# A change to a kernel

A Trainium2 kernel in Tile for eight cores. Each change is traced through the code before it is run; then its result is given, and at the end why.

## The inputs

From the reference program:

~~~python
D_MODEL = 1024
BATCH = 1
SEQ = 256
DEPTH = 2
GRID_W = 64
HEAD_DIM = 64
RMS_EPS = 1e-6
NEG_INF = -1e30
Q_BLOCK = 128
A_HEADS = 4
NA_ROWS_MAX = 8
NA_COLS = 16
B_HEADS = 4
DILATED_BRANCHES = ((128, 1), (512, 4), (2048, 16))
C_HEADS = 8
C_KV_HEADS = 2
ROPE_THETA = 10000.0
A_W = A_HEADS * HEAD_DIM
B_W = B_HEADS * HEAD_DIM
C_W = C_HEADS * HEAD_DIM
C_KV_W = C_KV_HEADS * HEAD_DIM
MIX_W = A_W + B_W + C_W
IN_SPLITS = (A_W, A_W, A_W, B_W, B_W, B_W, C_W, C_KV_W, C_KV_W)
IN_COLS = sum(IN_SPLITS)
N_GROUPS = 4
EXPERTS_PER_GROUP = 8
N_EXPERTS = N_GROUPS * EXPERTS_PER_GROUP
TOP_K_IN_GROUP = 2
D_EXPERT = 512
MOE_BLOCK = 256
kernel_name = "hybrid_na_dilated_gqa_hiermoe_encoder"
_drawn_inputs = setup_float32
def setup_float32(seed: int = 0) -> dict:
    key = jax.random.key(0)
    ks = jax.random.split(key, 16)
    f32 = jnp.float32
    nrm = jax.random.normal
    return {
        "x": nrm(ks[0], (BATCH, SEQ, D_MODEL), f32),
        "norm1_g": 1.0 + 0.05 * nrm(ks[1], (DEPTH, D_MODEL), f32),
        "w_in": nrm(ks[2], (DEPTH, D_MODEL, IN_COLS), f32) * D_MODEL ** -0.5,
        "qk_norm_g": 1.0 + 0.05 * nrm(ks[3], (DEPTH, 3, 2, HEAD_DIM), f32),
        "na_rpb": 0.1 * nrm(ks[4], (DEPTH, A_HEADS, 2 * NA_ROWS_MAX - 1, 2 * NA_COLS - 1), f32),
        "mix_norm_g": 1.0 + 0.05 * nrm(ks[5], (DEPTH, MIX_W), f32),
        "w_out": nrm(ks[6], (DEPTH, MIX_W, D_MODEL), f32) * MIX_W ** -0.5,
        "norm2_g": 1.0 + 0.05 * nrm(ks[7], (DEPTH, D_MODEL), f32),
        "w_router_group": nrm(ks[8], (DEPTH, D_MODEL, N_GROUPS), f32) * D_MODEL ** -0.5,
        "b_router_group": 0.01 * nrm(ks[9], (DEPTH, N_GROUPS), f32),
        "w_router_expert": nrm(ks[10], (DEPTH, D_MODEL, N_EXPERTS), f32) * D_MODEL ** -0.5,
        "b_router_expert": 0.01 * nrm(ks[11], (DEPTH, N_EXPERTS), f32),
        "w_gate": nrm(ks[12], (DEPTH, N_EXPERTS, D_MODEL, D_EXPERT), f32) * D_MODEL ** -0.5,
        "w_up": nrm(ks[13], (DEPTH, N_EXPERTS, D_MODEL, D_EXPERT), f32) * D_MODEL ** -0.5,
        "w_down": nrm(ks[14], (DEPTH, N_EXPERTS, D_EXPERT, D_MODEL), f32) * D_EXPERT ** -0.5,
    }
def setup_float32(seed=0):
    import zlib
    import numpy as np
    out = dict(_drawn_inputs(seed))
    spreads = {}
    factors = {'b_router_group': 5.938, 'b_router_expert': 3.823}
    for name, (base, spread) in spreads.items():
        noise = np.random.default_rng([zlib.crc32(name.encode()), seed]).standard_normal(out[name].shape)
        drawn = base * np.exp(spread * noise) if base else spread * noise
        out[name] = jnp.asarray(drawn.astype(out[name].dtype))
    for name, factor in factors.items():
        out[name] = (out[name] * factor).astype(out[name].dtype)
    return out
def setup_inputs():
    return {k: jnp.asarray(v).astype(jnp.bfloat16) for k, v in setup_float32(0).items()}
~~~

## The kernel

This version passes the check below. Parts that the changes do not touch are left out, as marked.

~~~python
import contextlib
import ml_dtypes
import numpy as np
import concourse.bass as bass
import concourse.tile as tile
from concourse import mybir
BF = mybir.dt.bfloat16
F32 = mybir.dt.float32
I32 = mybir.dt.int32
U32 = mybir.dt.uint32
ALU = mybir.AluOpType
ACT = mybir.ActivationFunctionType
X = mybir.AxisListType.X
ALLC = ("core_a", "core_b", "hbm")
GROUPS = [list(range(8))]
EPS = 1e-6
CAP = 64
def input_shard_spec():
    return {
        "x": (None, None, ALLC),
        "norm1_g": (None, ALLC),
        "norm2_g": (None, ALLC),
        "w_out": (None, None, ALLC),
        "w_router_group": (None, ALLC, None),
        "w_router_expert": (None, ALLC, None),
        "w_gate": (None, ALLC, None, None),
        "w_up": (None, ALLC, None, None),
        "w_down": (None, ALLC, None, None),
    }
def _pack(cols, dt):
    off, out, o = {}, [], 0
    for k, v in cols.items():
        off[k] = (o, v.shape[1])
        o += v.shape[1]
        out.append(np.broadcast_to(v, (128, v.shape[1])))
    return np.concatenate(out, 1).astype(dt), off
def _const_f32():
    p = np.arange(128)
    cols = {}
# ... lines 40 to 44 left out
    for j in range(2):
        t = 128 * j + p
        for ax, pos in enumerate((t // 64, t % 64)):
# ... lines 48 to 50 left out
            sin[:, j, ax, 1] = np.sin(ang)
    cols["cos"] = cos.reshape(128, 128)
    cols["sin"] = sin.reshape(128, 128)
    return _pack(cols, np.float32)
def _const_bf():
    p = np.arange(128)
    cols = {}
    cols["ident"] = np.eye(128)
    cols["tri"] = (p[:, None] < p[None, :]).astype(np.float32)
    cols["ones"] = np.ones((128, 128))
    cols["iota"] = np.arange(256.0)[None]
    return _pack(cols, ml_dtypes.bfloat16)
def _core_tables():
    p = np.arange(128)
    keys = np.arange(256)
    tabs = np.zeros((8, 128, 2, 512), np.float32)
    for core in range(8):
        for j in range(2):
            q = 128 * j + p
            if core < 4:
                c = q % 64
                st = np.clip(c - 8, 0, 48)
                kc = keys % 64
                ok = (kc[None] >= st[:, None]) & (kc[None] < st[:, None] + 16)
                b = np.where(ok, 0.0, -1e30)
            else:
                h = core - 4
                slope = 2.0 ** (-8.0 * (h + 1) / 4)
                d = np.abs(q[:, None] - keys[None])
                cnt = (d <= 64).astype(int) + ((d % 4 == 0) & (d <= 256)) + ((d % 16 == 0) & (d <= 1024))
                b = np.where(cnt > 0, -slope * d + np.log(np.maximum(cnt, 1)), -1e30)
            hi = b.astype(ml_dtypes.bfloat16).astype(np.float64)
            lo = np.where(b < -1e29, 0.0, b - hi)
            tabs[core, :, 0, j * 256:(j + 1) * 256] = hi
            tabs[core, :, 1, j * 256:(j + 1) * 256] = lo
    flip = np.zeros((8, 128, 128), np.float32)
    for core in range(4):
        for hh in range(2):
            for u in range(64):
                flip[core, 64 * hh + 63 - u, 64 * hh + u] = 1.0
    full = np.concatenate([tabs.reshape(8, 128, 1024), flip], 2).astype(ml_dtypes.bfloat16)
    iot = np.zeros((8, 128, 8), np.uint32)
    for core in range(8):
        iot[core, :, 0:4] = np.arange(4) + 4 * core
        iot[core, :, 4:8] = np.arange(4)
    return full, iot
def kernel(tc, ins, outs):
# ... lines 98 to 107 left out
    with contextlib.ExitStack() as ctx:
        const = ctx.enter_context(tc.sbuf_pool(name="const", bufs=1))
        wexp = ctx.enter_context(tc.sbuf_pool(name="wexp", bufs=5))
        wattn = ctx.enter_context(tc.sbuf_pool(name="wattn", bufs=2))
        ex = ctx.enter_context(tc.sbuf_pool(name="ex", bufs=1))
        sb = ctx.enter_context(tc.sbuf_pool(name="sb", bufs=1))
        sm = ctx.enter_context(tc.sbuf_pool(name="sm", bufs=1))
        psm = ctx.enter_context(tc.psum_pool(name="psm", bufs=4))
        psg = ctx.enter_context(tc.psum_pool(name="psg", bufs=2))
        pst = ctx.enter_context(tc.psum_pool(name="pst", bufs=2))
        def mmt(shape, dt=F32, name="mmt"):
            return psm.tile(shape, dt, tag="mm", name=name)
        def tt(shape, dt=F32, name="tt"):
            return pst.tile(shape, dt, tag="t", name=name)
        cf = const.tile([128, cf_np.shape[1]], F32, name="cf")
        cb = const.tile([128, cb_np.shape[1]], BF, name="cb")
        def CF(k):
            o, n = cf_off[k]
            return cf[:, o:o + n]
        def CB(k):
            o, n = cb_off[k]
            return cb[:, o:o + n]
        ident = CB("ident")
        xin = const.tile([128, 2, 128], BF, name="xin")
        nc.sync.dma_start(out=xin[:], in_=ins["x"][0].rearrange("(j p) c -> p j c", p=128))
        gnb = const.tile([128, 4], BF, name="gnb")
# ... lines 134 to 136 left out
        depth = 4
        def small(out, in_):
            small_q.append((out, in_))
        def flush(n=99):
            for o, i_ in small_q[:n]:
                nc.sync.dma_start(out=o, in_=i_)
            del small_q[:n]
        def bulk(out, in_):
            i = nc.sync.dma_start(out=out, in_=in_)
            if len(bulk_q) >= depth:
                tc.add_manual_dep(i.ins, bulk_q[-depth].ins.name,
                                  mybir.DependencyInfo(mybir.DependencyClass.Sync, mybir.DependencyReason.DATA), reason="pace")
            bulk_q.append(i)
            flush(1)
        win_t, wout_t, gqk_t, rp_t, wr_t, rb_t, g2_t = [], [], [], [], [], [], []
        def load_win(l):
            win = wattn.tile([128, 8, 384], BF, name="win", bufs=1)
            w = ins["w_in"][l].rearrange("(k p) n -> p k n", p=128)
            ab = (pid // 4) * 768 + (pid % 4) * 64
            starts = [ab, pid * 64 + 1536, ab + 256, (pid // 4) * 64 + 2048, ab + 512, (pid // 4) * 64 + 2176]
            for i, s in enumerate(starts):
                bulk(win[:, :, 64 * i:64 * i + 64], w[:, :, bass.ds(s, 64)])
            win_t.append(win)
        def load_small(l):
            gq = wattn.tile([128, 4, 64], BF, name="gq")
# ... lines 162 to 165 left out
            rp = wattn.tile([128, 2, 256], BF, name="rp")
# ... lines 167 to 172 left out
        def load_small2(l):
            wrb = wattn.tile([128, 36], BF, name="wrb")
# ... lines 175 to 177 left out
            rbb = wattn.tile([128, 40], BF, name="rbb")
# ... lines 179 to 182 left out
            g2 = wattn.tile([128, 128], BF, name="g2")
            small(g2[:], ins["norm2_g"][l:l + 1, :].broadcast_to([128, 128]))
            g2_t.append(g2)
        def load_wout(l):
            wo = wattn.tile([128, 8, 128], BF, name="wo")
            for s in range(2):
                bulk(wo[64 * s:64 * s + 64, :, :], ins["w_out"][l, 512 * s:512 * s + 512, :].rearrange("(r d) n -> d r n", d=64))
            wout_t.append(wo)
        wts = [[], []]
        def load_expert(l, e):
            wg = wexp.tile([128, 8, 512], BF, name="wg")
            wu = wexp.tile([128, 8, 512], BF, name="wu")
            wd = wexp.tile([128, 4, 1024], BF, name="wd")
            for src, dst in ((ins["w_gate"], wg), (ins["w_up"], wu), (ins["w_down"], wd)):
                kk = dst.shape[1]
                v = src[l, e].rearrange("(k p) n -> p k n", p=128)
                for hh in range(4):
                    ks = slice(hh * kk // 4, (hh + 1) * kk // 4)
                    bulk(dst[:, ks, :], v[:, ks, :])
            wts[l].append((wg, wu, wd))
        tab = const.tile([128, 1152], BF, name="tab")
        flip = tab[:, 1024:1152]
        iot = const.tile([128, 8], U32, name="iot")
        mg = const.tile([128, 2], BF, name="mg")
# ... lines 207 to 225 left out
        onec = const.tile([128, 1], F32, name="onec")
        nc.vector.memset(onec[:], 1.0 / 1024)
        blk = const.tile([128, 2], F32, name="blk")
# ... lines 229 to 231 left out
        nhalf = const.tile([128, 8], F32, name="nhalf")
        nc.vector.memset(nhalf[:], -0.5)
        gn = const.tile([128, 4], F32, name="gn")
        mgf = const.tile([128, 2], F32, name="mgf")
        hTall = ex.tile([128, 8, 256], BF, name="hTall")
        OTall = ex.tile([128, 8, 256], BF, name="OTall")
        h2all = ex.tile([128, 8, 256], BF, name="h2all")
        yrc = ex.tile([128, 8, 256], BF, name="yrc")
        lga = [ex.tile([128, 8, 82], F32, name="lga")] * 2
        s1a = [ex.tile([128, 8, 2], F32, name=f"s1a{l}") for l in range(2)]
        s2a = [ex.tile([128, 8, 4], F32, name=f"s2a{l}") for l in range(2)]
        oall = [hTall[:, 4 * j:4 * j + 4, :].rearrange("p a (b c) -> p (a b) c", b=2) for j in range(2)]
        shared = [hTall, OTall, h2all, yrc, lga[0], *s1a, *s2a]
        AG = "R p f -> S p R f"
        x2 = sb.tile([128, 2, 128], F32, name="x2")
        nc.gpsimd.tensor_copy(x2[:], xin[:])
        with tc.collective(replica_groups=GROUPS, shared_outs=[t[:] for t in shared], sems=16) as cc:
            sems = cc.sems
            def send(dst, src, sem):
                cc.remote_dma_broadcast_einops(dst, src, remote_sem=sem, repeat=AG)
            def recv(dst, sem):
                cc.wait_inc(sem, 16, acquire=[dst])
            def rsqrt(v, shape, name, bufs=1):
                r = sm.tile(shape, F32, name=name, bufs=bufs)
                n = int(np.prod(shape[1:]))
                nh = nhalf[:, 0:n]
                if len(shape) == 3:
                    nh = nh.rearrange("p (a b) -> p a b", a=shape[1])
                nc.gpsimd.tensor_tensor(r[:], v[:], nh, ALU.pow)
                return r
            x1T = None
            for l in range(2):
                S = sems[7 * l:7 * l + 7]
                xgT = sb.tile([128, 256], BF, name="xgT")
                xT = sb.tile([128, 256], F32, name="xT")
# ... lines 267 to 284 left out
                sq1 = sb.tile([128, 256], F32, name="sq1")
# ... lines 286 to 289 left out
                ss1 = sm.tile([128, 2], F32, name="ss1")
                nc.vector.tensor_copy(ss1[:], pss[:])
                send(s1a[l][:], ss1[:], S[1])
                if l == 1:
# ... lines 294 to 296 left out
                    x2 = sb.tile([128, 2, 128], F32, name="x2")
                    nc.scalar.copy(x2[:], ptx[:])
                gq = gqk_t[l]
                gcos = sb.tile([128, 2, 2, 64], F32, name="gcos")
                gsin = sb.tile([128, 2, 2, 64], F32, name="gsin")
                gs = sb.tile([128, 4, 64], F32, name="gs")
# ... lines 303 to 315 left out
                v1 = sm.tile([128, 2], F32, name="v1")
                nc.vector.tensor_reduce(v1[:], s1a[l][:].rearrange("p r j -> p j r"), X, ALU.add)
                nc.vector.tensor_scalar(v1[:], v1[:], EPS, None, ALU.add)
                ev1 = sm.tile([128, 2], F32, name="ev1")
                nc.vector.tensor_scalar(ev1[:], v1[:], EPS, None, ALU.mult)
                r1 = rsqrt(v1, [128, 2], "r1")
                qkT = sb.tile([128, 2, 2, 128], BF, name="qkT")
                V = sb.tile([128, 2, 128], BF, name="V")
                for j in range(2):
# ... lines 325 to 328 left out
                    sq = sm.tile([128, 4, 64], F32, name="sqp", tag="s1k", bufs=4)
                    nc.scalar.activation(sq[:].rearrange("p a b -> p (a b)"), pp[:, 0:256], ACT.Square)
                    ss4 = sm.tile([128, 4], F32, name="ss4", bufs=2)
                    nc.vector.tensor_reduce(ss4[:], sq[:], X, ALU.add)
                    r4v = sm.tile([128, 4], F32, name="r4v", bufs=2)
# ... lines 334 to 336 left out
                    un = sm.tile([128, 2, 2, 64], F32, name="un", tag="s1k", bufs=4)
                    nc.vector.tensor_tensor(un[:, :, 0, :], ppv[:, :, 0, :], gs[:, 0:4:2, :], ALU.mult)
                    ca = sm.tile([128, 2, 64], F32, name="ca", bufs=2)
                    nc.vector.tensor_tensor(ca[:], ppv[:, :, 1, :], gcos[:, j], ALU.mult)
                    cs = sm.tile([128, 2, 64], F32, name="cs", bufs=2)
# ... lines 342 to 347 left out
                    qk = sm.tile([128, 4, 64], BF, name="qk", bufs=2)
                    nc.vector.tensor_tensor(qk[:], un[:].rearrange("p q s d -> p (q s) d"),
                                            r4[:].unsqueeze(2).broadcast_to([128, 4, 64]), ALU.mult)
                    nc.scalar.activation(V[:, j, :], pp[:, 256:384], ACT.Copy, scale=r1[:, j:j + 1])
                    pq = tt([128, 2, 128], BF, name="pq")
                    for i in range(2):
                        nc.tensor.transpose(pq[:, i, :], qk[:].rearrange("p a b -> p (a b)")[:, 128 * i:128 * i + 128], ident)
                    nc.vector.tensor_copy(qkT[:, :, j, :], pq[:])
                if l == 0:
                    nc.gpsimd.tensor_copy(mgf[:], mg[:])
                sca = [psg.tile([128, 256], F32, name=f"scA{j}", tag="gu") for j in range(2)]
                scc = mmt([128, 512], name="scC")
                sc = [sca[0][:], sca[1][:], scc[:, 0:256], scc[:, 256:512]]
                for j in range(2):
                    nc.tensor.matmul(sc[j], lhsT=ident, rhs=tab[:, 256 * j:256 * j + 256], start=True, stop=False)
                    nc.tensor.matmul(sc[j], lhsT=flip, rhs=rp_t[l][:, j, :], start=False, stop=False)
                    nc.tensor.matmul(sc[j], lhsT=ident, rhs=tab[:, 512 + 256 * j:768 + 256 * j], start=False, stop=False)
                for s in range(2):
                    for j in range(2):
                        nc.tensor.matmul(sc[2 * s + j], lhsT=qkT[64 * s:64 * s + 64, 0, j, :],
                                         rhs=qkT[64 * s:64 * s + 64, 1].rearrange("p a b -> p (a b)"), start=(s == 1), stop=True)
                nm = sm.tile([128, 4], F32, name="nm")
                lsum = sm.tile([128, 4], F32, name="lsum")
                rl = sm.tile([128, 4], F32, name="rl")
                P = sb.tile([128, 4, 256], BF, name="P")
                PT = sb.tile([128, 2, 2, 2, 128], BF, name="PT")
                op = mmt([128, 256], name="op")
                for s in range(2):
                    for j in range(2):
                        i = 2 * s + j
                        nc.vector.tensor_reduce(nm[:, i:i + 1], sc[i], X, ALU.max, negate=True)
                        nc.scalar.activation(P[:, i, :], sc[i], ACT.Exp, bias=nm[:, i:i + 1],
                                             accum_out=lsum[:, i:i + 1])
                for s in range(2):
                    ptp = tt([128, 2, 2, 128], BF, name="ptp")
                    for j in range(2):
                        i = 2 * s + j
# ... lines 385 to 396 left out
                OT = sb.tile([128, 256], BF, name="OT")
                nc.vector.tensor_scalar(OT[:], op[:], mgf[:, l:l + 1], None, ALU.mult)
                sqo = sb.tile([128, 256], F32, name="sq1")
# ... lines 400 to 404 left out
                sso = sm.tile([128, 4], F32, name="sso")
# ... lines 406 to 409 left out
                gv_ = sm.tile([128, 2, 3], F32, name="gv")
# ... lines 411 to 425 left out
                x1 = sb.tile([128, 2, 128], F32, name="x1")
                ta = sm.tile([128, 2, 128], F32, name="ta", tag="s1k", bufs=4)
                tb = sm.tile([128, 2, 128], F32, name="tb", tag="s1k", bufs=4)
                h2u = sb.tile([128, 2, 128], BF, name="h2u")
                lgp = sm.tile([128, 2, 41], F32, name="lgp")
                junk = sm.tile([128, 128], F32, name="junk")
# ... lines 432 to 435 left out
                tcc = sm.tile([128, 2, 128], F32, name="tcc", tag="s1k", bufs=4)
# ... lines 437 to 445 left out
                x1T = sb.tile([128, 256], F32, name="x1T")
# ... lines 447 to 449 left out
                wrg = sm.tile([128, 40], F32, name="wrg")
# ... lines 451 to 460 left out
                if l == 0:
                    x1gT = sb.tile([128, 256], F32, name="x1gT")
# ... lines 463 to 466 left out
                v2 = sm.tile([128, 2], F32, name="v2")
                nc.vector.tensor_reduce(v2[:], lgv[:, :, 40, :], X, ALU.add)
                nc.vector.tensor_scalar(v2[:], v2[:], 1.0 / 1024, EPS, ALU.mult, ALU.add)
                r2 = rsqrt(v2, [128, 2], "r2")
                lgs = sm.tile([128, 2, 40], F32, name="lgs")
                nc.vector.tensor_reduce(lgs[:], lgv[:, :, 0:40, :], X, ALU.add)
                h2n = sb.tile([128, 2, 8, 128], BF, name="h2n")
                for j in range(2):
                    nc.scalar.activation(h2n[:, j], h2all[:, :, 128 * j:128 * j + 128], ACT.Copy, scale=r2[:, j:j + 1])
                lg = sm.tile([128, 2, 40], F32, name="lg")
                for j in range(2):
                    nc.vector.scalar_tensor_tensor(lg[:, j], lgs[:, j, 0:40], r2[:, j:j + 1], rb_t[l][:], ALU.mult, ALU.add)
                g8v = sm.tile([128, 2, 8], F32, name="g8v")
                g8i = sm.tile([128, 2, 8], U32, name="g8i")
                for j in range(2):
                    nc.vector.max(g8v[:, j], lg[:, j, 0:8])
                for j in range(2):
                    nc.vector.max_index(g8i[:, j], g8v[:, j], lg[:, j, 0:8])
                pen = sm.tile([128, 2, 4], F32, name="pen")
                nc.vector.tensor_tensor(pen[:], iot[:, 4:8].unsqueeze(1).broadcast_to([128, 2, 4]),
                                        g8i[:, :, 0:1].broadcast_to([128, 2, 4]), ALU.not_equal)
                em = sm.tile([128, 2, 4, 8], F32, name="em")
# ... lines 489 to 491 left out
                e8v = sm.tile([128, 2, 8], F32, name="e8v")
                e8i = sm.tile([128, 2, 8], U32, name="e8i")
# ... lines 494 to 497 left out
                eq = sm.tile([128, 2, 2, 4], F32, name="eq")
                nc.vector.tensor_tensor(eq[:], iot[:, 0:4].unsqueeze(1).unsqueeze(1).broadcast_to([128, 2, 2, 4]),
                                        e8i[:, :, 0:2].unsqueeze(3).broadcast_to([128, 2, 2, 4]), ALU.is_equal)
                M = sm.tile([128, 2, 4], BF, name="M")
                nc.vector.tensor_tensor(M[:], eq[:, :, 0], eq[:, :, 1], ALU.add)
                Mn = sm.tile([128, 2, 4], BF, name="Mn")
                nc.vector.tensor_scalar(Mn[:], M[:], 1.0, 1024.0, ALU.subtract, ALU.mult)
                pr = tt([128, 3, 4], name="pr")
                nc.tensor.matmul(pr[:, 0], lhsT=CB("tri"), rhs=M[:, 0], start=True, stop=False)
                nc.tensor.matmul(pr[:, 0], lhsT=ident, rhs=Mn[:, 0], start=False, stop=True)
                nc.tensor.matmul(pr[:, 1], lhsT=CB("tri"), rhs=M[:, 1], start=True, stop=False)
                nc.tensor.matmul(pr[:, 1], lhsT=CB("ones"), rhs=M[:, 0], start=False, stop=False)
                nc.tensor.matmul(pr[:, 1], lhsT=ident, rhs=Mn[:, 1], start=False, stop=True)
                for j in range(2):
                    nc.tensor.matmul(pr[:, 2], lhsT=CB("ones"), rhs=M[:, j], start=(j == 0), stop=(j == 1))
                rk = sb.tile([128, 3, 4], F32, name="rk")
                nc.vector.tensor_copy(rk[:], pr[:])
                cnt = sb.tile([128, 5], I32, name="cnt")
                def onehot(dst, es, b):
                    n = len(range(4)[es])
                    nc.vector.tensor_tensor(dst, CB("iota")[:, 64 * b:64 * b + 64].unsqueeze(1).unsqueeze(1).broadcast_to([128, 2, n, 64]),
                                            rk[:, 0:2, es].unsqueeze(3).broadcast_to([128, 2, n, 64]), ALU.is_equal)
                O1 = sb.tile([128, 2, 4, 64], BF, name="O1")
                for hf in range(2):
                    es = slice(2 * hf, 2 * hf + 2)
                    onehot(O1[:, :, es, :], es, 0)
                ngm = sm.tile([128, 2], F32, name="ngm")
                nc.gpsimd.tensor_scalar(ngm[:], g8v[:, :, 0], -1.0, None, ALU.mult)
                gex = sm.tile([128, 2, 4], F32, name="gex")
                gsum = sm.tile([128, 2], F32, name="gsum")
                for j in range(2):
                    nc.scalar.activation(gex[:, j], lg[:, j, 0:4], ACT.Exp, bias=ngm[:, j:j + 1], accum_out=gsum[:, j:j + 1])
                dl = sm.tile([128, 2], F32, name="dl")
                nc.gpsimd.tensor_tensor(dl[:], e8v[:, :, 1], e8v[:, :, 0], ALU.subtract)
                ed = sm.tile([128, 2], F32, name="ed")
                nc.scalar.activation(ed[:], dl[:], ACT.Exp)
                den = sm.tile([128, 2], F32, name="den")
                nc.vector.scalar_tensor_tensor(den[:], ed[:], 1.0, gsum[:], ALU.add, ALU.mult)
                nc.vector.tensor_scalar(den[:], den[:], 2.0, None, ALU.mult)
                ww = sm.tile([128, 2, 2], F32, name="ww")
                nc.vector.reciprocal(ww[:, :, 0], den[:])
                nc.vector.tensor_tensor(ww[:, :, 1], ww[:, :, 0], ed[:], ALU.mult)
                wq = sm.tile([128, 2, 2, 4], F32, name="wq")
                nc.vector.tensor_tensor(wq[:], eq[:], ww[:].unsqueeze(3).broadcast_to([128, 2, 2, 4]), ALU.mult)
                W = sb.tile([128, 2, 4], F32, name="W")
                nc.vector.tensor_tensor(W[:], wq[:, :, 0], wq[:, :, 1], ALU.add)
                Whl = sb.tile([128, 2, 4, 2], BF, name="Whl")
                nc.vector.tensor_copy(Whl[:, :, :, 0], W[:])
                nc.vector.tensor_tensor(Whl[:, :, :, 1], W[:], Whl[:, :, :, 0], ALU.subtract)
                nc.vector.tensor_copy(cnt[:, 0:4], rk[:, 2, :])
                nc.vector.tensor_reduce(cnt[:, 4:5], rk[:, 2, :], X, ALU.max)
                def gather(pgx, ov, name):
                    for R in range(8):
                        for j in range(2):
                            nc.tensor.matmul(pgx[:, R, :], lhsT=h2n[:, j, R, :], rhs=ov(j),
                                             start=(j == 0), stop=(j == 1))
                    xg = sb.tile([128, 8, 64], BF, name=name)
                    return xg
                def scatter_tabs(psx, psw, ov, e):
                    for j in range(2):
                        for n in range(2):
                            nc.tensor.transpose(psx[64 * n:64 * n + 64, j, :], ov(j), ident)
                    for n in range(2):
                        for j in range(2):
                            nc.tensor.matmul(psw[64 * n:64 * n + 64, :], lhsT=ov(j), rhs=Whl[:, j, e, :],
                                             start=(j == 0), stop=(j == 1), skip_group_check=True)
                def gate_up(e, xg):
                    wg, wu, _ = wts[l][e]
                    gu = psg.tile([128, 2, 2, 2, 64], F32, name="gu", tag="gu")
                    for half in range(2):
                        for gi, wt in enumerate((wg, wu)):
                            for f2 in range(2):
                                ft = 2 * half + f2
                                for k in range(8):
                                    nc.tensor.matmul(gu[:, half, gi, f2, :], lhsT=wt[:, k, 128 * ft:128 * ft + 128],
                                                     rhs=xg[:, k, :], start=(k == 0), stop=(k == 7))
                    hh = sm.tile([128, 4, 64], BF, name="hh", bufs=2)
                    for half in range(2):
                        th = sm.tile([128, 2, 64], F32, name="th", bufs=2)
                        nc.scalar.activation(th[:], gu[:, half, 0], ACT.Tanh, scale=0.5)
                        sg = sm.tile([128, 2, 64], F32, name="sg", bufs=2)
                        nc.vector.scalar_tensor_tensor(sg[:], th[:], 1.0, gu[:, half, 0], ALU.add, ALU.mult)
                        nc.vector.tensor_tensor(hh[:, 2 * half:2 * half + 2, :], sg[:], gu[:, half, 1], ALU.mult)
                    return hh
                def down(e, hh, ws):
                    wd = wts[l][e][2]
                    py = tt([128, 512], name="py")
                    for ft in range(4):
                        for n in range(2):
                            nc.tensor.matmul(py[64 * n:64 * n + 64, :], lhsT=hh[:, ft, :], rhs=wd[:, ft, 512 * n:512 * n + 512],
                                             start=(ft == 0), stop=(ft == 3), skip_group_check=True)
                    yb = sm.tile([128, 512], BF, name="yb", bufs=2)
                    if e % 2 == 0:
                        nc.scalar.activation(yb[:], py[:], ACT.Copy, scale=ws)
                    else:
                        nc.vector.tensor_scalar(yb[:], py[:], ws, None, ALU.mult)
                    return yb
                xgs = []
                for e in range(4):
                    pgx = mmt([128, 8, 64], name="pgx")
                    xg = gather(pgx, lambda j: O1[:, j, e, :], f"xg{e}")
                    if e % 2 == 0:
                        nc.scalar.copy(xg[:], pgx[:])
                    else:
                        nc.vector.tensor_copy(xg[:], pgx[:])
                    xgs.append(xg)
                hhs = [gate_up(0, xgs[0])]
                Sc = sb.tile([128, 4, 2, 128], BF, name="Sc")
                Ws = sb.tile([128, 4], F32, name="Ws")
                ys = None
                for e in range(4):
                    if e < 3:
                        hhs.append(gate_up(e + 1, xgs[e + 1]))
                    if e == 0:
                        psw = tt([128, 4, 2], name="psw")
                        for e2 in range(2):
                            psx = tt([128, 2, 2, 128], BF, name="psx")
                            for ei in range(2):
                                scatter_tabs(psx[:, ei], psw[:, 2 * e2 + ei, :], lambda j: O1[:, j, 2 * e2 + ei, :], 2 * e2 + ei)
                            nc.vector.tensor_copy(Sc[:, 2 * e2:2 * e2 + 2], psx[:])
                        nc.vector.tensor_reduce(Ws[:], psw[:], X, ALU.add)
                    yb = down(e, hhs[e], Ws[:, e:e + 1])
                    if ys is None:
                        ys = [mmt([128, 512], name=f"ys{i}") for i in range(4)]
                    for j in range(2):
                        for n in range(2):
                            nc.tensor.matmul(ys[2 * j + n][:], lhsT=Sc[64 * n:64 * n + 64, e, j, :], rhs=yb[64 * n:64 * n + 64, :],
                                             start=(e == 0), stop=(e == 3))
                def extra(e, b):
                    Ox = sm.tile([128, 2, 1, 64], BF, name="Ox")
                    onehot(Ox[:], slice(e, e + 1), b)
                    pgx = tt([128, 8, 64], name="pgxx")
                    xg = gather(pgx, lambda j: Ox[:, j, 0, :], "xgx")
                    nc.vector.tensor_copy(xg[:], pgx[:])
                    hh = gate_up(e, xg)
                    psx = tt([128, 2, 128], BF, name="psxx")
                    Scx = sm.tile([128, 2, 128], BF, name="Scx")
                    for j in range(2):
                        for n in range(2):
                            nc.tensor.transpose(psx[64 * n:64 * n + 64, j, :], Ox[:, j, 0, :], ident)
                    nc.vector.tensor_copy(Scx[:], psx[:])
                    psw = tt([128, 2], name="pswx")
                    for n in range(2):
                        for j in range(2):
                            nc.tensor.matmul(psw[64 * n:64 * n + 64, :], lhsT=Ox[:, j, 0, :], rhs=Whl[:, j, e, :],
                                             start=(j == 0), stop=(j == 1), skip_group_check=True)
                    Wx = sm.tile([128, 1], F32, name="Wx")
                    nc.vector.tensor_reduce(Wx[:], psw[:], X, ALU.add)
                    yb = down(e, hh, Wx[:])
                    for j in range(2):
                        for n in range(2):
                            nc.tensor.matmul(ys[2 * j + n][:], lhsT=Scx[64 * n:64 * n + 64, j, :], rhs=yb[64 * n:64 * n + 64, :],
                                             start=False, stop=True, skip_group_check=True)
                mx = nc.values_load(cnt[0:1, 4:5], min_val=0, max_val=256)
                with tc.If(mx > CAP):
                    for e in range(4):
                        ce = nc.values_load(cnt[0:1, e:e + 1], min_val=0, max_val=256)
                        with tc.If(ce > CAP):
                            extra(e, 1)
                            with tc.If(ce > 2 * CAP):
                                extra(e, 2)
                                extra(e, 3)
                yT = sb.tile([128, 8, 2, 128], BF, name="yT")
                for j in range(2):
                    nc.vector.tensor_copy(yT[:, 0:4, j, :], ys[2 * j][:].rearrange("p (s c) -> p s c", s=4))
                    nc.scalar.copy(yT[:, 4:8, j, :], ys[2 * j + 1][:].rearrange("p (s c) -> p s c", s=4))
                cc.remote_dma_broadcast_einops(yrc[:], yT[:].rearrange("p s j c -> p (s j c)"), remote_sem=S[6],
                                               rearrange="R p (S f) -> S p R f")
                if l == 0:
                    for e in range(1, 4):
                        load_expert(1, e)
                recv(yrc[:], S[6])
                if l == 1:
                    ob = sb.tile([128, 2, 128], BF, name="ob")
                    for j in range(2):
                        pxo = mmt([128, 128], name="pxo")
                        for R in range(8):
                            nc.tensor.matmul(pxo[:], lhsT=ident, rhs=yrc[:, R, 128 * j:128 * j + 128], start=(R == 0), stop=(R == 7))
# ... lines 676 to 682 left out
~~~

## The check

Each version is built for the chip and then run in the instruction-level simulator with its race detector on. The run must end, and the outputs must be finite and agree with the reference within bounds. A version can fail by a data race, a semaphore race, a deadlock, NaN or inf, wrong values, a read of memory that it has not written, or a refusal by the build. The simulator fills memory that was never written with NaN and refuses most reads of bytes that still belong to an earlier tile. Tile gives a tile its slot at its first write; tiles of one tag take their slots in the order in which the code first writes them, while other ready work may be reordered; a deadlock over slots is found when the kernel is built.

## Change 1, to the kernel above

~~~diff
--- before.py
+++ after.py
@@ -14,7 +14,7 @@
 ALLC = ("core_a", "core_b", "hbm")
 GROUPS = [list(range(8))]
 EPS = 1e-6
-CAP = 64
+CAP = 96
 def input_shard_spec():
     return {
         "x": (None, None, ALLC),
@@ -58,7 +58,7 @@
     cols["ident"] = np.eye(128)
     cols["tri"] = (p[:, None] < p[None, :]).astype(np.float32)
     cols["ones"] = np.ones((128, 128))
-    cols["iota"] = np.arange(256.0)[None]
+    cols["iota"] = np.arange(288.0)[None]
     return _pack(cols, ml_dtypes.bfloat16)
 def _core_tables():
     p = np.arange(128)
@@ -113,8 +113,11 @@
         sb = ctx.enter_context(tc.sbuf_pool(name="sb", bufs=1))
         sm = ctx.enter_context(tc.sbuf_pool(name="sm", bufs=1))
         psm = ctx.enter_context(tc.psum_pool(name="psm", bufs=4))
-        psg = ctx.enter_context(tc.psum_pool(name="psg", bufs=2))
+        psg = ctx.enter_context(tc.psum_pool(name="psg", bufs=1))
         pst = ctx.enter_context(tc.psum_pool(name="pst", bufs=2))
+        gub = [psg.tile([128, 2, 2, CAP], F32, name=f"gub{i}") for i in range(2)]
+        for g in gub:
+            nc.vector.memset(g[:], 0.0)
         def mmt(shape, dt=F32, name="mmt"):
             return psm.tile(shape, dt, tag="mm", name=name)
         def tt(shape, dt=F32, name="tt"):
@@ -355,7 +358,7 @@
                     nc.vector.tensor_copy(qkT[:, :, j, :], pq[:])
                 if l == 0:
                     nc.gpsimd.tensor_copy(mgf[:], mg[:])
-                sca = [psg.tile([128, 256], F32, name=f"scA{j}", tag="gu") for j in range(2)]
+                sca = [mmt([128, 256], name=f"scA{j}") for j in range(2)]
                 scc = mmt([128, 512], name="scC")
                 sc = [sca[0][:], sca[1][:], scc[:, 0:256], scc[:, 256:512]]
                 for j in range(2):
@@ -503,24 +506,26 @@
                 Mn = sm.tile([128, 2, 4], BF, name="Mn")
                 nc.vector.tensor_scalar(Mn[:], M[:], 1.0, 1024.0, ALU.subtract, ALU.mult)
                 pr = tt([128, 3, 4], name="pr")
+                for j in range(2):
+                    nc.tensor.matmul(pr[:, 2], lhsT=CB("ones"), rhs=M[:, j], start=(j == 0), stop=(j == 1))
                 nc.tensor.matmul(pr[:, 0], lhsT=CB("tri"), rhs=M[:, 0], start=True, stop=False)
                 nc.tensor.matmul(pr[:, 0], lhsT=ident, rhs=Mn[:, 0], start=False, stop=True)
                 nc.tensor.matmul(pr[:, 1], lhsT=CB("tri"), rhs=M[:, 1], start=True, stop=False)
                 nc.tensor.matmul(pr[:, 1], lhsT=CB("ones"), rhs=M[:, 0], start=False, stop=False)
                 nc.tensor.matmul(pr[:, 1], lhsT=ident, rhs=Mn[:, 1], start=False, stop=True)
-                for j in range(2):
-                    nc.tensor.matmul(pr[:, 2], lhsT=CB("ones"), rhs=M[:, j], start=(j == 0), stop=(j == 1))
                 rk = sb.tile([128, 3, 4], F32, name="rk")
                 nc.vector.tensor_copy(rk[:], pr[:])
-                cnt = sb.tile([128, 5], I32, name="cnt")
-                def onehot(dst, es, b):
+                cnt = sb.tile([128, 8], I32, name="cnt")
+                def onehot(dst, es, o, w):
                     n = len(range(4)[es])
-                    nc.vector.tensor_tensor(dst, CB("iota")[:, 64 * b:64 * b + 64].unsqueeze(1).unsqueeze(1).broadcast_to([128, 2, n, 64]),
-                                            rk[:, 0:2, es].unsqueeze(3).broadcast_to([128, 2, n, 64]), ALU.is_equal)
-                O1 = sb.tile([128, 2, 4, 64], BF, name="O1")
-                for hf in range(2):
-                    es = slice(2 * hf, 2 * hf + 2)
-                    onehot(O1[:, :, es, :], es, 0)
+                    nc.vector.tensor_tensor(dst, CB("iota")[:, o:o + w].unsqueeze(1).unsqueeze(1).broadcast_to([128, 2, n, w]),
+                                            rk[:, 0:2, es].unsqueeze(3).broadcast_to([128, 2, n, w]), ALU.is_equal)
+                O1 = sb.tile([128, 2, 4, CAP], BF, name="O1")
+                onehot(O1[:, :, 0:1, :], slice(0, 1), 0, CAP)
+                nc.vector.tensor_reduce(cnt[:, 4:5], rk[:, 2, :], X, ALU.max)
+                onehot(O1[:, :, 1:2, :], slice(1, 2), 0, CAP)
+                nc.vector.tensor_scalar(cnt[:, 5:6], cnt[:, 4:5], 1, CAP, ALU.max, ALU.min)
+                onehot(O1[:, :, 2:4, :], slice(2, 4), 0, CAP)
                 ngm = sm.tile([128, 2], F32, name="ngm")
                 nc.gpsimd.tensor_scalar(ngm[:], g8v[:, :, 0], -1.0, None, ALU.mult)
                 gex = sm.tile([128, 2, 4], F32, name="gex")
@@ -545,14 +550,11 @@
                 nc.vector.tensor_copy(Whl[:, :, :, 0], W[:])
                 nc.vector.tensor_tensor(Whl[:, :, :, 1], W[:], Whl[:, :, :, 0], ALU.subtract)
                 nc.vector.tensor_copy(cnt[:, 0:4], rk[:, 2, :])
-                nc.vector.tensor_reduce(cnt[:, 4:5], rk[:, 2, :], X, ALU.max)
-                def gather(pgx, ov, name):
-                    for R in range(8):
+                def gather(pgx, ov, h):
+                    for R in range(4 * h, 4 * h + 4):
                         for j in range(2):
-                            nc.tensor.matmul(pgx[:, R, :], lhsT=h2n[:, j, R, :], rhs=ov(j),
+                            nc.tensor.matmul(pgx[:, R - 4 * h, :], lhsT=h2n[:, j, R, :], rhs=ov(j),
                                              start=(j == 0), stop=(j == 1))
-                    xg = sb.tile([128, 8, 64], BF, name=name)
-                    return xg
                 def scatter_tabs(psx, psw, ov, e):
                     for j in range(2):
                         for n in range(2):
@@ -561,30 +563,34 @@
                         for j in range(2):
                             nc.tensor.matmul(psw[64 * n:64 * n + 64, :], lhsT=ov(j), rhs=Whl[:, j, e, :],
                                              start=(j == 0), stop=(j == 1), skip_group_check=True)
-                def gate_up(e, xg):
+                def gate_up(e, xg, w, hb):
                     wg, wu, _ = wts[l][e]
-                    gu = psg.tile([128, 2, 2, 2, 64], F32, name="gu", tag="gu")
+                    hh = sm.tile([128, 4, w], BF, name=f"hh{w}", bufs=hb)
                     for half in range(2):
+                        gu = gub[half]
                         for gi, wt in enumerate((wg, wu)):
                             for f2 in range(2):
                                 ft = 2 * half + f2
                                 for k in range(8):
-                                    nc.tensor.matmul(gu[:, half, gi, f2, :], lhsT=wt[:, k, 128 * ft:128 * ft + 128],
-                                                     rhs=xg[:, k, :], start=(k == 0), stop=(k == 7))
-                    hh = sm.tile([128, 4, 64], BF, name="hh", bufs=2)
-                    for half in range(2):
-                        th = sm.tile([128, 2, 64], F32, name="th", bufs=2)
-                        nc.scalar.activation(th[:], gu[:, half, 0], ACT.Tanh, scale=0.5)
-                        sg = sm.tile([128, 2, 64], F32, name="sg", bufs=2)
-                        nc.vector.scalar_tensor_tensor(sg[:], th[:], 1.0, gu[:, half, 0], ALU.add, ALU.mult)
-                        nc.vector.tensor_tensor(hh[:, 2 * half:2 * half + 2, :], sg[:], gu[:, half, 1], ALU.mult)
+                                    lw = wt[:, k, 128 * ft:128 * ft + 128]
+                                    if w == CAP:
+                                        with tc.issue_after(mv.ins):
+                                            nc.tensor.matmul(gu[:, gi, f2, :].shape_from_register(shp), lhsT=lw,
+                                                             rhs=xg[:, k, :].shape_from_register(shp), start=(k == 0), stop=(k == 7))
+                                    else:
+                                        nc.tensor.matmul(gu[:, gi, f2, 0:w], lhsT=lw, rhs=xg[:, k, :], start=(k == 0), stop=(k == 7))
+                        th = sm.tile([128, 2, CAP], F32, name="th", bufs=2)
+                        nc.scalar.activation(th[:, :, 0:w], gu[:, 0, :, 0:w], ACT.Tanh, scale=0.5)
+                        sg = sm.tile([128, 2, CAP], F32, name="sg", bufs=2)
+                        nc.vector.scalar_tensor_tensor(sg[:, :, 0:w], th[:, :, 0:w], 1.0, gu[:, 0, :, 0:w], ALU.add, ALU.mult)
+                        nc.vector.tensor_tensor(hh[:, 2 * half:2 * half + 2, :], sg[:, :, 0:w], gu[:, 1, :, 0:w], ALU.mult)
                     return hh
                 def down(e, hh, ws):
                     wd = wts[l][e][2]
                     py = tt([128, 512], name="py")
                     for ft in range(4):
                         for n in range(2):
-                            nc.tensor.matmul(py[64 * n:64 * n + 64, :], lhsT=hh[:, ft, :], rhs=wd[:, ft, 512 * n:512 * n + 512],
+                            nc.tensor.matmul(py[64 * n:64 * n + 64, :], lhsT=hh[:, ft, 0:64], rhs=wd[:, ft, 512 * n:512 * n + 512],
                                              start=(ft == 0), stop=(ft == 3), skip_group_check=True)
                     yb = sm.tile([128, 512], BF, name="yb", bufs=2)
                     if e % 2 == 0:
@@ -594,42 +600,75 @@
                     return yb
                 xgs = []
                 for e in range(4):
-                    pgx = mmt([128, 8, 64], name="pgx")
-                    xg = gather(pgx, lambda j: O1[:, j, e, :], f"xg{e}")
-                    if e % 2 == 0:
-                        nc.scalar.copy(xg[:], pgx[:])
-                    else:
-                        nc.vector.tensor_copy(xg[:], pgx[:])
+                    xg = sb.tile([128, 8, CAP], BF, name=f"xg{e}")
+                    for h in range(2):
+                        pgx = mmt([128, 4, CAP], name="pgx")
+                        gather(pgx, lambda j: O1[:, j, e, :], h)
+                        if h == 0:
+                            nc.vector.tensor_copy(xg[:, 0:4, :], pgx[:])
+                        else:
+                            nc.scalar.copy(xg[:, 4:8, :], pgx[:])
                     xgs.append(xg)
-                hhs = [gate_up(0, xgs[0])]
-                Sc = sb.tile([128, 4, 2, 128], BF, name="Sc")
-                Ws = sb.tile([128, 4], F32, name="Ws")
+                    if e == 0:
+                        n_max = nc.tensor.value_load(cnt[0:1, 5:6], min_val=1, max_val=CAP)
+                        shp = nc.tensor.shape_register(l)
+                        mv = nc.tensor.move_shape([shp], [[(1, n_max)]])
+                hhs = [gate_up(0, xgs[0], CAP, 4)]
+                Sc = sb.tile([128, 5, 2, 128], BF, name="Sc")
+                Ws = sb.tile([128, 5], F32, name="Ws")
                 ys = None
                 for e in range(4):
                     if e < 3:
-                        hhs.append(gate_up(e + 1, xgs[e + 1]))
+                        hhs.append(gate_up(e + 1, xgs[e + 1], CAP, 4))
                     if e == 0:
-                        psw = tt([128, 4, 2], name="psw")
+                        psw = tt([128, 5, 2], name="psw")
                         for e2 in range(2):
                             psx = tt([128, 2, 2, 128], BF, name="psx")
                             for ei in range(2):
-                                scatter_tabs(psx[:, ei], psw[:, 2 * e2 + ei, :], lambda j: O1[:, j, 2 * e2 + ei, :], 2 * e2 + ei)
+                                scatter_tabs(psx[:, ei], psw[:, 2 * e2 + ei, :], lambda j: O1[:, j, 2 * e2 + ei, 0:64], 2 * e2 + ei)
                             nc.vector.tensor_copy(Sc[:, 2 * e2:2 * e2 + 2], psx[:])
+                        psx = tt([128, 2, 128], BF, name="psx")
+                        for j in range(2):
+                            for ei in range(4):
+                                nc.tensor.transpose(psx[32 * ei:32 * ei + 32, j, :], O1[:, j, ei, 64:96], ident)
+                        for ei in range(4):
+                            for j in range(2):
+                                nc.tensor.matmul(psw[32 * ei:32 * ei + 32, 4, :], lhsT=O1[:, j, ei, 64:96], rhs=Whl[:, j, ei, :],
+                                                 start=(j == 0), stop=(j == 1), skip_group_check=True)
+                        nc.vector.tensor_copy(Sc[:, 4], psx[:])
                         nc.vector.tensor_reduce(Ws[:], psw[:], X, ALU.add)
                     yb = down(e, hhs[e], Ws[:, e:e + 1])
                     if ys is None:
                         ys = [mmt([128, 512], name=f"ys{i}") for i in range(4)]
+                    if e == 3:
+                        yb2 = sm.tile([128, 2, 512], BF, name="yb2")
+                        for n in range(2):
+                            py = tt([128, 512], name="pyo")
+                            for ft in range(4):
+                                for ei in range(4):
+                                    nc.tensor.matmul(py[32 * ei:32 * ei + 32, :], lhsT=hhs[ei][:, ft, 64:96],
+                                                     rhs=wts[l][ei][2][:, ft, 512 * n:512 * n + 512],
+                                                     start=(ft == 0), stop=(ft == 3), skip_group_check=True)
+                            if n == 0:
+                                nc.scalar.activation(yb2[:, n], py[:], ACT.Copy, scale=Ws[:, 4:5])
+                            else:
+                                nc.vector.tensor_scalar(yb2[:, n], py[:], Ws[:, 4:5], None, ALU.mult)
                     for j in range(2):
                         for n in range(2):
                             nc.tensor.matmul(ys[2 * j + n][:], lhsT=Sc[64 * n:64 * n + 64, e, j, :], rhs=yb[64 * n:64 * n + 64, :],
-                                             start=(e == 0), stop=(e == 3))
+                                             start=(e == 0), stop=False)
+                for n in range(2):
+                    for j in range(2):
+                        nc.tensor.matmul(ys[2 * j + n][:], lhsT=Sc[:, 4, j, :], rhs=yb2[:, n], start=False, stop=True)
                 def extra(e, b):
                     Ox = sm.tile([128, 2, 1, 64], BF, name="Ox")
-                    onehot(Ox[:], slice(e, e + 1), b)
-                    pgx = tt([128, 8, 64], name="pgxx")
-                    xg = gather(pgx, lambda j: Ox[:, j, 0, :], "xgx")
-                    nc.vector.tensor_copy(xg[:], pgx[:])
-                    hh = gate_up(e, xg)
+                    onehot(Ox[:], slice(e, e + 1), CAP + 64 * b, 64)
+                    xg = sm.tile([128, 8, 64], BF, name="xgx")
+                    for h in range(2):
+                        pgx = tt([128, 4, 64], name="pgxx")
+                        gather(pgx, lambda j: Ox[:, j, 0, :], h)
+                        nc.vector.tensor_copy(xg[:, 4 * h:4 * h + 4, :], pgx[:])
+                    hh = gate_up(e, xg, 64, 1)
                     psx = tt([128, 2, 128], BF, name="psxx")
                     Scx = sm.tile([128, 2, 128], BF, name="Scx")
                     for j in range(2):
@@ -649,14 +688,14 @@
                             nc.tensor.matmul(ys[2 * j + n][:], lhsT=Scx[64 * n:64 * n + 64, j, :], rhs=yb[64 * n:64 * n + 64, :],
                                              start=False, stop=True, skip_group_check=True)
                 mx = nc.values_load(cnt[0:1, 4:5], min_val=0, max_val=256)
-                with tc.If(mx > CAP):
+                with tc.If(mx > CAP, preferred_fallthrough_block=False):
                     for e in range(4):
                         ce = nc.values_load(cnt[0:1, e:e + 1], min_val=0, max_val=256)
-                        with tc.If(ce > CAP):
-                            extra(e, 1)
-                            with tc.If(ce > 2 * CAP):
+                        with tc.If(ce > CAP, preferred_fallthrough_block=False):
+                            extra(e, 0)
+                            with tc.If(ce > CAP + 64, preferred_fallthrough_block=False):
+                                extra(e, 1)
                                 extra(e, 2)
-                                extra(e, 3)
                 yT = sb.tile([128, 8, 2, 128], BF, name="yT")
                 for j in range(2):
                     nc.vector.tensor_copy(yT[:, 0:4, j, :], ys[2 * j][:].rearrange("p (s c) -> p s c", s=4))
~~~

### Trace

1. The diff, hunk by hunk.
   - `CAP` goes from 64 to 96, and `iota` from 256 to 288 bf16 columns.
   - `psg` becomes `bufs=1`, with two persistent banks `gub0` and `gub1` zeroed by VectorE.
   - `scA0/1` move to tag `mm`.
   - The `pr[:, 2]` matmuls move first. `cnt` gets 8 columns and `onehot` takes an offset and a width. `O1` is 96 wide and `cnt[:, 5:6]` is new.
   - `gather` works in halves of `[128, 4, 96]`.
   - `gate_up` uses `gub[half]`, a register shape, and `hh96` (bufs=4) or `hh64` (bufs=1).
   - `down` reads columns 0:64.
   - `xg{e}` is 96 wide. The tensor queue gains `value_load`, `shape_register` and `move_shape`.
   - `Sc`, `Ws` and `psw` get a fifth entry. `pyo` and `yb2` handle slots 64..95 of all four experts.
   - `extra` covers ranks from 96 up. `xgx` moves from `sb` to `sm`.

2. PSUM space. `psm` has 4 banks, `gub0/1` take 2 and `pst` takes 2, so 8 in all. A `gub` is 2·2·96·4 = 1536 B and a `pgx` half is 4·96·4 = 1536 B. Each fits a 2 KiB bank.

3. Could tag `mm` starve with `scA` added? `scA0`, `scA1`, `scC` and `op` are four tiles over four slots. Later, eight `pgx` halves rotate, each released by its copy into `xg`. `ys0..3` are first written after all of those copies. Each wait is on an earlier consumer that needs no later `mm` tile.

4. Tag `t`. `psw` holds one slot while three `psx` tiles pass through the other, each freed by its copy to `Sc`. `tensor_reduce(Ws...)` frees `psw` before `py`. At e=3, `py`, `pyo` and `pyo` rotate over two slots, and `yb`/`yb2` evacuate them.

5. Does moving `pr[:, 2]` break accumulation? All groups share one bank, and the Trainium skill's PSUM page says a first matmul clears the bits of the whole bank on its quadrants. Here `pr[:, 2]` ends, then `pr[:, 0]` starts and ends, then `pr[:, 1]`. No group is open across another's start, and data outside the output is kept.

6. Ranks and `iota`. Unrouted tokens get about -1024 from `Mn`, so they match nothing. Above 256 bf16 rounds odd integers (257 becomes 256), but a rank is at most 255. `extra` b=0,1,2 covers 96..159, 160..223 and 224..287. The test `ce > CAP + 64` matches those offsets.

7. Columns that the register shape skips. If n_max is 70, `gu[:, gi, f2, :].shape_from_register(shp)` writes 70 of 96 columns, while tanh reads all 96. In layer 0 the rest hold zero from `nc.vector.memset(g[:], 0.0)`; in layer 1 they hold finite old values. Those slots have zero one-hots, so `Ws` and `Sc` there are zero. `rhs=xg` is written over all 96 columns by the two copies.

8. Order around `mv`. `cnt[:, 5:6]` is written by VectorE from `cnt[:, 4:5]`, clamped to 1..96, before `value_load` names it. `tc.issue_after(mv.ins)` keeps each register-shaped matmul behind `move_shape` on the tensor queue. Layer l uses `shape_register(l)`, so layer 1's move does not replace layer 0's shape. `extra` passes w=64 and takes the static branch.

9. The `gub` reuse. Expert 1 half 0 overwrites `gub0` after expert 0's tanh, `sg` and `hh` reads. Tile tracks those as WAR on one tile. Within one bank, the four (gi, f2) groups run one after another.

10. Overflow slots. `psx[32 * ei:32 * ei + 32, j, :]` starts at 0/32/64/96, which are legal column tiles. In `pyo`, ei is inside ft, so four groups are open in one bank, but in four different quadrants; the zero region is per quadrant, so they are independent. Row 32·ei+u is expert ei, slot 64+u in `Sc[:, 4]`, `Ws[:, 4]` and `yb2` alike. The final `ys` matmuls add with `start=False`.

11. SBUF space. Growth per partition:
    - `iota` 64, `O1` 512, `xg` 2048, `Sc` 512.
    - `hh`: 4·768 + 512 - 1024 = 2560.
    - `th` and `sg`: 4·256 = 1024.
    - `yb2` 2048. `xgx` only changes pool.
    - Sum: 8768 B. No hunk removes any SBUF tile of size.

12. Is there room for 8768 B? The printed tiles after the change, rounded to 32 B:
    - const: `cf` 1024 (cos and sin as printed), `cb` 1344, `xin` 512, `tab` 2304, eight small ones 256. Total 5440.
    - `wexp`: 3·8192·5 = 122880.
    - `wattn`: `win` 6144, `gq` 1024, `rp` 2048, `wrb` and `rbb` 384, `g2` 512, `wo` 4096. Total 14208.
    - `ex`: four at 4096, `lga` 2624, `s1a`/`s2a` 384. Total 19392.

13. Continued.
    - `sb`: `x2`, `xT`, `sq1`, `gcos`, `gsin`, `gs`, `qkT`, `x1`, `x1T`, `x1gT` at 1024 make 10240. `xgT`, `V`, `OT`, `h2u`, `ob` at 512 make 2560. `P` and `PT` 4096, `h2n` 4096, `xg` 6144, `O1` 1536, `Sc` 2560, `yT` 4096, small 192. Total 35520.
    - `sm`: `s1k` 4096; `ca`, `cs`, `qk` 3072; `hh` 3584; `th` and `sg` 3072; `yb` 2048; `yb2` 2048; `xgx` 1024; `Scx` 512; `Ox` 256; `junk` 512; about 2700 of small tiles. Total about 22900.
    - Everything: about 220340 B, or 215.2 KiB. Tiles in omitted lines could only add.

14. Against the limit. The Trainium skill's SBUF page gives 224 KiB active and about 208 KiB usable (212992 B) after the 16 KiB descriptor scratch. Before the change the total was about 211570 B, which fits with roughly 1.4 KiB free. That agrees with the passing code's savings: `lga` is one tile used twice and `oall` is laid over `hTall`. Afterwards the sum exceeds the limit by about 7300 B. Every tag keeps its slots for the whole `ExitStack`, so pools do not share space. The remaining doubt is whether the scratch is really withheld here, since the printed local DMAs are all issued from `nc.sync`; lines 98 to 107 are not visible. Without that reserve, 229376 B would hold it.

15. Weighing. The arithmetic, accumulation groups, stale columns and register order all close. The riskiest new access is the full-width tanh read of `gub`, closed by the initial memset. The one fault standing is space: five unshrunk `wexp` sets plus 8768 B more than a nearly full SBUF. It would be met first, at build, on every schedule. The forecast is a refusal for lack of SBUF space, with passing possible if the scratch is not reserved.

Verdict before the run: the build refuses it (chance of passing: 37 in 100).

### Result

The version was refused by the build.

~~~text
ValueError: Not enough space for pool "sm" with 22.40625 kb per partition, max_allocated=0 in MemoryType.SB. There was 14.53125 kb per partition left
Pool allocated at kernel.py:132
~~~

## Trying a fix

Step 14 found it. Pool `sm` asks for 22.40625 KiB with 14.53125 left, so 7.875 KiB (8064 B) is missing, close to its estimate. A repair must free that; tiles with disjoint lives can share slots: `P`/`xg0`/`yb2`, `PT`/`xg1`, `h2n`/`yT`.

~~~diff
--- before.py
+++ after.py
@@ -373,6 +373,6 @@
                 lsum = sm.tile([128, 4], F32, name="lsum")
                 rl = sm.tile([128, 4], F32, name="rl")
-                P = sb.tile([128, 4, 256], BF, name="P")
-                PT = sb.tile([128, 2, 2, 2, 128], BF, name="PT")
+                P = sb.tile([128, 4, 256], BF, name="P", tag="pa")
+                PT = sb.tile([128, 2, 2, 2, 128], BF, name="PT", tag="pb")
                 op = mmt([128, 256], name="op")
                 for s in range(2):
@@ -474,5 +474,5 @@
                 lgs = sm.tile([128, 2, 40], F32, name="lgs")
                 nc.vector.tensor_reduce(lgs[:], lgv[:, :, 0:40, :], X, ALU.add)
-                h2n = sb.tile([128, 2, 8, 128], BF, name="h2n")
+                h2n = sb.tile([128, 2, 8, 128], BF, name="h2n", tag="h2y")
                 for j in range(2):
                     nc.scalar.activation(h2n[:, j], h2all[:, :, 128 * j:128 * j + 128], ACT.Copy, scale=r2[:, j:j + 1])
@@ -601,5 +601,5 @@
                 xgs = []
                 for e in range(4):
-                    xg = sb.tile([128, 8, CAP], BF, name=f"xg{e}")
+                    xg = sb.tile([128, 8, CAP], BF, name=f"xg{e}", tag=("pa", "pb", "xg2", "xg3")[e])
                     for h in range(2):
                         pgx = mmt([128, 4, CAP], name="pgx")
@@ -642,5 +642,5 @@
                         ys = [mmt([128, 512], name=f"ys{i}") for i in range(4)]
                     if e == 3:
-                        yb2 = sm.tile([128, 2, 512], BF, name="yb2")
+                        yb2 = sb.tile([128, 2, 512], BF, name="yb2", tag="pa")
                         for n in range(2):
                             py = tt([128, 512], name="pyo")
@@ -697,5 +697,5 @@
                                 extra(e, 1)
                                 extra(e, 2)
-                yT = sb.tile([128, 8, 2, 128], BF, name="yT")
+                yT = sb.tile([128, 8, 2, 128], BF, name="yT", tag="h2y")
                 for j in range(2):
                     nc.vector.tensor_copy(yT[:, 0:4, j, :], ys[2 * j][:].rearrange("p (s c) -> p s c", s=4))
~~~

The shared slots free 4096 B for `yT`, 3072 B for `xg0` and `xg1`, and 2048 B for `yb2`: 9216 B against 8064 B. Each later tile waits only for earlier readers, and `yT` is written after the last `gather` in `extra`, so no slot cycle is expected. The risk is a fault that the space refusal hid, in the register-shaped matmuls or the moved PSUM tiles; it weighs less than the closed arithmetic. Chance of passing: 80 in 100.

The patched version passed the check.

The run confirms that the 9216 B freed are enough and that no second fault showed on the inputs tested; the patched version was not run on a chip. The patch cures the fault for the check and keeps every part of the change. It gives up separate slots: layer 1's `h2n` must wait for the send that reads layer 0's `yT`. No hunk was tested alone, so the least sufficient sharing is not proven.

## Why change 1 failed

A pool must fit in the SBUF bytes that earlier pools leave, as the message shows; the Trainium skill's SBUF page puts usable space near 208 KiB. In these `bufs=1` pools each default tag keeps its own slot, even where lifetimes do not meet.

Before the change only a narrow margin protected these lines: 8768 B of growth less 8064 B missing leaves about 704 B.

On a chip. The build refuses this version, so no program exists and nothing reaches a chip.

The trace in hindsight. Steps 11 to 14 decided it, by the real cause. The growth of 8768 B in step 11 recounts correctly, and step 13's "about 22900" for `sm` is close to the 22944 B that the build asked for.

Step 14 is false twice. "roughly 1.4 KiB free" should be about 704 B, and "about 7300 B" should be 8064 B.

The printed tiles outside `sm` sum to 197440 B. With the 14880 B left that makes 212320 B, 672 B under 212992. Steps 12 and 13 rested on partly left-out lines; whether unseen tiles or a slightly lower limit make up the 672 B is not shown.

The result answers step 14's doubt as far as the printed lines go: with 229376 B available, the printed tiles outside `sm` would have left 31936 B, so some space is held back unless left-out lines hold 17056 B more. The build stopped before steps 3 to 10 could be tested. The patched version then passed with those parts of the change in place, so no fault in them showed on the inputs tested.

To carry over. When a change widens several tiles in a nearly full SBUF, add the growth in bytes per partition, including `bufs` and new tags, and compare it with the room left; then look for tiles of separate lifetimes that could share a tag.
